# A change to a kernel

A Trainium2 kernel in raw Bass. Each change is traced through the code before it is run; then its result is given, and at the end why.

## The inputs

From the reference program:

~~~python
D_MODEL = 1024
BATCH = 1
SEQ = 512
DEPTH = 1
CHUNK = 64
PLE_DIM = 256
SB_HEADS = 8
SB_HEAD_DIM = 64
SB_WIDTH = SB_HEADS * SB_HEAD_DIM
SGU_GROUPS = 8
SGU_WIDTH = 512
SGU_GROUP_DIM = SGU_WIDTH // SGU_GROUPS
SGU_BLOCK = 128
QBLK = 128
N_EXPERTS = 32
TOP_K = 4
D_EXPERT = 1024
SWIGLU_ALPHA = 1.702
SWIGLU_LIMIT = 7.0
MOE_BLOCK = 128
EPS = 1e-6
SPLITS = (SB_WIDTH, SB_WIDTH, SB_WIDTH, SGU_WIDTH, SGU_WIDTH, D_MODEL, D_MODEL)
IN_COLS = sum(SPLITS)
kernel_name = 'hybrid_stickbreak_sgu_moe_block'
_drawn_inputs = setup_inputs
def setup_inputs(seed: int = 0) -> dict:
    key = jax.random.key(seed)
    ks = jax.random.split(key, 24)
    f32 = jnp.float32
    nrm = lambda k, shape, s: jax.random.normal(k, shape, f32) * s
    gain = lambda k, shape: 1.0 + 0.02 * jax.random.normal(k, shape, f32)
    return {
        'x': jax.random.normal(ks[0], (BATCH, SEQ, D_MODEL), f32),
        'p': jax.random.normal(ks[1], (DEPTH, BATCH, SEQ, PLE_DIM), f32),
        'g_mix': gain(ks[2], (DEPTH, D_MODEL)),
        'w_in': nrm(ks[3], (DEPTH, D_MODEL, IN_COLS), D_MODEL ** -0.5),
        'w_out_a': nrm(ks[4], (DEPTH, SB_WIDTH, D_MODEL), SB_WIDTH ** -0.5),
        'w_out_b': nrm(ks[5], (DEPTH, SGU_WIDTH, D_MODEL), SGU_WIDTH ** -0.5),
        'w_out': nrm(ks[6], (DEPTH, D_MODEL, D_MODEL), D_MODEL ** -0.5),
        'sgu_norm': gain(ks[7], (DEPTH, SGU_WIDTH)),
        'sgu_w': nrm(ks[8], (DEPTH, SGU_GROUPS, SGU_BLOCK, SGU_BLOCK), SGU_BLOCK ** -0.5),
        'sgu_b': 1.0 + 0.02 * jax.random.normal(ks[9], (DEPTH, SGU_GROUPS, SGU_BLOCK), f32),
        'g_moe': gain(ks[10], (DEPTH, D_MODEL)),
        'w_router': nrm(ks[11], (DEPTH, D_MODEL, N_EXPERTS), D_MODEL ** -0.5),
        'b_router': nrm(ks[12], (DEPTH, N_EXPERTS), 0.01),
        'w1': nrm(ks[13], (DEPTH, N_EXPERTS, D_MODEL, 2 * D_EXPERT), D_MODEL ** -0.5),
        'b1': nrm(ks[14], (DEPTH, N_EXPERTS, 2 * D_EXPERT), 0.02),
        'w2': nrm(ks[15], (DEPTH, N_EXPERTS, D_EXPERT, D_MODEL), D_EXPERT ** -0.5),
        'b2': nrm(ks[16], (DEPTH, N_EXPERTS, D_MODEL), 0.02),
        'g_ple': gain(ks[17], (DEPTH, D_MODEL)),
        'w_ple_gate': nrm(ks[18], (DEPTH, D_MODEL, D_MODEL), D_MODEL ** -0.5),
        'w_ple_proj': nrm(ks[19], (DEPTH, PLE_DIM, D_MODEL), PLE_DIM ** -0.5),
        'g_final': gain(ks[20], (D_MODEL,)),
    }
def setup_inputs(seed=0):
    import zlib
    import numpy as np
    out = dict(_drawn_inputs(seed))
    spreads = {}
    factors = {'b1': 6.145, 'b2': 7.048, 'g_ple': 45.33, 'g_final': 8.691}
    for name, (base, spread) in spreads.items():
        noise = np.random.default_rng([zlib.crc32(name.encode()), seed]).standard_normal(out[name].shape)
        drawn = base * np.exp(spread * noise) if base else spread * noise
        out[name] = jnp.asarray(drawn.astype(out[name].dtype))
    for name, factor in factors.items():
        out[name] = (out[name] * factor).astype(out[name].dtype)
    return out
~~~

## The kernel

This version passes the check below. Parts that the changes do not touch are left out, as marked.

~~~python
from contextlib import ExitStack
import concourse.bass as bass
from concourse import mybir
ALU = mybir.AluOpType
ACT = mybir.ActivationFunctionType
F32 = mybir.dt.float32
BF16 = mybir.dt.bfloat16
I32 = mybir.dt.int32
U32 = mybir.dt.uint32
AX_X = mybir.AxisListType.X
P = 128
EPS = 1e-6
SWIGLU_ALPHA = 1.702
SWIGLU_LIMIT = 7.0
TOP_K = 4
SLOTS = 64
SGU_CHUNK = 64
def hybrid_block(nc, x, p, g_mix, w_in, w_out_a, w_out_b, w_out, sgu_norm, sgu_w, sgu_b, g_moe, w_router,
                 b_router, w1, b1, w2, b2, g_ple, w_ple_gate, w_ple_proj, g_final, out, dbg=None):
    T, D = x.shape[1], x.shape[2]
    NT = T // P
    KD = D // P
    WIDTH = w_out_a.shape[1]
    KW = WIDTH // P
    HD = 64
    HP = WIDTH // (2 * HD)
    GROUPS = sgu_w.shape[1]
    E = w_router.shape[2]
    DE = w2.shape[2]
    PLE = p.shape[3]
    KP = PLE // P
    MAX_BLOCKS = (E * (SLOTS - 1) + T * TOP_K) // SLOTS
    NG = MAX_BLOCKS + 1
    ROWS = T + SLOTS
    CH = KD * WIDTH
    assert CH == 4096 and D == 1024 and DE == 1024 and NT == 4 and E == 32
    with ExitStack() as ctx:
        def sb(name, shape, dt=F32):
            return ctx.enter_context(nc.sbuf_tensor(name, shape, dt))
        def sem(name):
            return ctx.enter_context(nc.semaphore(name))
        c_rows = nc.dram_tensor("c_rows", (T, D), F32).ap()
        acc_rows = nc.dram_tensor("acc_rows", (ROWS, D), F32).ap()
        pp_rows = nc.dram_tensor("pp_rows", (T, D), F32).ap()
# ... lines 45 to 47 left out
        def chunk(i, lo=0, n=CH):
            return arena[:, i * CH + lo:i * CH + lo + n]
# ... lines 50 to 88 left out
        small = sb("small", [P, 64])
# ... lines 90 to 100 left out
        side_i = sb("side_i", [P, E + 1], I32)
        perm_i = sb("perm_i", [P, E + 1], I32)
        g_idx = sb("g_idx", [SLOTS, 1], I32)
        s_idx = sb("s_idx", [P, 1], I32)
# ... lines 105 to 107 left out
        ATT = (NT + 3 + 2 + 1) * P
# ... lines 109 to 127 left out
        heavy = sb("heavy", [P, 6, E])
        n_heavy = sb("n_heavy", [P, 8])
        zeros_e = sb("zeros_e", [P, E])
        posm = sb("posm", [P, NT, E])
        pos = sb("pos", [P, NT * TOP_K])
        pos_i = sb("pos_i", [P, 3, NT * TOP_K], I32)
        pos_f = lg[:, 0, 0:2 * NT * TOP_K].rearrange("p (a j) -> p a j", a=2)
        load_i = pos_i[:, :, :].rearrange("p a j -> p (a j)")[:, 0:E]
        tab_t = mask[:, :, :].rearrange("p (a t) e -> p a (t e)", a=2)
        ps = ctx.enter_context(nc.psum_tensor("ps", [P, 8, 512], F32))
        place_sums = ps[:, 1, 0:3 * E + 1]
        s = {n: sem(n) for n in (
            "g_mix_in", "small_in", "g_bc_in", "wm_in", "bias_in", "x_again", "const_dve", "const_pool", "ident_ok",
            "sq_done", "rms_ok", "sqrt_done", "xn_ok", "xT_tr", "aT_act", "aT_dve", "wm_tr", "wmT_ok",
            "unit_done", "evac_act", "evac_dve", "z_done", "tri_done",
            "abs_ok", "ln_ok", "exp_ok", "sp_ok", "sp_masked", "w_ok", "w_masked",
            "ln_stats", "ln_std", "vs_ok", "ob_ok", "ob_tmp", "merged_ok", "oa_ok",
            "h_ok", "h_sq", "h_var", "h_std", "c_ok", "c_tr", "cT_ok", "logit_done", "c_written", "acc_done",
            "top_ok", "gexp_ok", "mask_ok", "rank_done", "route_ok", "place_ok", "place_done", "table_done", "first_ok", "tables_ok",
            "dve_step", "act_step", "pool_step", "bias_ok",
            "tx_done", "xg_in", "xT_ok", "hA_done", "hB_done", "glu_ok", "sig_ok", "act_ok",
            "tA_done", "actT_ok", "mm2lo_done", "y_done", "y_ok", "y_free", "sel_ok", "moe_step", "tx_turn", "dma_turn", "load_turn",
            "p_in", "p_tr", "pT_ok", "pp_done", "pp_ok", "pp_written", "pp_in", "t_sq", "t_var", "t_std", "t_rec",
            "h_tr", "hT_act", "hT_dve",
            "pg_done", "pg_sig", "h2_ok", "f_sq", "f_var", "f_std", "out_ok", "out_written",
        )}
        w1_in = [sem(f"w1_in_{j}") for j in range(4)]
        w2lo_in = [sem(f"w2lo_in_{j}") for j in range(2)]
        w2hi_in = [sem(f"w2hi_in_{j}") for j in range(2)]
        x_in = [sem(f"x_in_{t}") for t in range(NT)]
        ring_in = {c: sem(f"ring_in_{c}") for c in (2, 3, 6, 7)}
        GROUP_BUF = {"q": 2, "k": 3, "v": 6, "vs": 7, "u": 2, "ga0": 3, "ga1": 6, "gb0": 7, "gb1": 2,
                     "woa": 3, "wob": 2, "wo0": 7, "wo1": 6}
        LOAD_ORDER = ["q", "k", "v", "vs", "u", "ga0", "ga1", "gb0", "gb1", "woa", "wo1", "wo0", "wob"]
        COLS = {"q": 0, "k": 1, "v": 2, "u": 3, "vs": 4, "ga0": 5, "ga1": 6, "gb0": 7, "gb1": 8}
        fill = [(g, j) for g in ("vs", "u", "ga0", "ga1", "gb0", "gb1") for j in range(4)]
        units = [(g, j) for g in ("q", "k", "v") for j in range(4)]
        pe_plan = [("unit", u) for u in units]
        PER = len(fill) // HP // 2
        for hp in range(HP):
# ... lines 168 to 176 left out
        pe_plan += [("unit", ("woa", j)) for j in range(KD)] + [("unit", ("wob", j)) for j in range(KD)]
        units = [a for k, a in pe_plan if k == "unit"]
        MIX_UNITS = len(units)
        units += [("wo", j) for j in range(2 * NT)]
        ON_ACT = ("q", "v", "vs", "u", "ga0", "ga1", "gb0", "gb1", "out")
        evac_of, counts = {}, {"evac_act": 0, "evac_dve": 0}
        for u in units:
            e = "evac_act" if u[0] in ON_ACT else "evac_dve"
            counts[e] += 1
            evac_of[u] = (e, counts[e])
        unit_no = {u: i + 1 for i, u in enumerate(units)}
        def unit_bank(u):
            return ps[:, 6 + (unit_no[u] - 1) % 2, :]
        last_unit = {g: (g, 3) for g in COLS} | {"woa": ("woa", KD - 1), "wob": ("wob", KD - 1)}
        ring_count = {}
        seen = {c: 0 for c in ring_in}
        prev_in_buf, last_of = {}, {}
        for g in LOAD_ORDER:
            c = GROUP_BUF[g]
            seen[c] += 1
            ring_count[g] = 16 * seen[c]
            prev_in_buf[g] = last_of.get(c)
            last_of[c] = g
        def tr_bank(t):
            return 6 * (t % 2)
        def logit_ps(t):
            return ps[:, 3 if t == NT - 1 else 2, t * E:(t + 1) * E]
        def ring_wait(eng, g):
            eng.wait_ge(ring_in[GROUP_BUF[g]], ring_count[g])
        OFF = {0: 0, 1: 512, 3: 896, 2: 1024}
        w_in_v = w_in[0].rearrange("(k p) n -> p k n", p=P)
        def ring_view(g, k=KD):
            return chunk(GROUP_BUF[g]).rearrange("p (k n) -> p k n", k=k)
        x_v = x[0].rearrange("(t p) d -> p t d", p=P)
        out_v = out[0].rearrange("(t p) d -> p t d", p=P)
        w1_v = w1[0].rearrange("e (k p) n -> p e k n", p=P)
        w2_v = w2[0].rearrange("e (k p) n -> p e k n", p=P)
        wproj = chunk(10, 0, 2048).rearrange("p (k n) -> p k n", k=KP)
        p_sb = chunk(10, 2048, 1024).rearrange("p (t c) -> p t c", t=NT)
        pT = chunk(10, 3072, 1024).rearrange("p (k t) -> p k t", k=KP)
        pp_out = chunk(7).rearrange("p (t n) -> p t n", t=NT)
        wg = w1_buf[:, 0, 0]
        pp = chunk(8).rearrange("p (t n) -> p t n", t=NT)
        gf_bc = chunk(2, 0, 1024)
        hf = chunk(4).rearrange("p (t c) -> p t c", t=NT)
        hT = [chunk(5, 1024 * t, 1024).rearrange("p (k t) -> p k t", k=KD) for t in range(NT)]
        outs_sb = chunk(6).rearrange("p (t c) -> p t c", t=NT)
        sg = [chunk(7, 1024 * i, 1024) for i in range(2)]
        wg_in = [sem(f"wg_in_{n}") for n in range(2)]
        acc_in = [sem(f"acc_in_{t}") for t in range(NT)]
        block = ctx.enter_context(nc.Block())
        @block.sync
        def _(sp):
            def load_group(g):
# ... lines 231 to 234 left out
                elif g in ("woa", "wob"):
                    w = w_out_a if g == "woa" else w_out_b
                    src = w[0].rearrange("(k p) n -> p k n", p=P)
                else:
                    n = int(g[2])
                    src = w_out[0].rearrange("(k p) n -> p k n", p=P)[:, 4 * n:4 * n + 4, :]
# ... lines 241 to 244 left out
            with nc.allow_non_contiguous_dma(reason="gains by feature on partitions: 20 kB once"):
                sp.dma_start(g_mix_c[:], g_mix[0].rearrange("(k p) -> p k", p=P)).then_inc(s["g_mix_in"], 16)
            load_group(LOAD_ORDER[0])
            with nc.allow_non_contiguous_dma(reason="gains by feature on partitions: 20 kB once"):
                sp.dma_start(sgu_g_c[:], sgu_norm[0].rearrange("(k p) -> p k", p=P)).then_inc(s["small_in"], 16)
                sp.dma_start(g_ple_c[:], g_ple[0].rearrange("(k p) -> p k", p=P)).then_inc(s["small_in"], 16)
            for j in range(GROUPS):
                sp.dma_start(sgu_b_bc[64 * (j % 2):64 * (j % 2) + 64, j // 2, :],
                             sgu_b[0, j:j + 1, :].to_broadcast([64, P])).then_inc(s["small_in"], 16)
            sp.dma_start(b_router_bc[:], b_router[0:1, :].to_broadcast([P, E])).then_inc(s["small_in"], 16)
            sp.dma_start(w_router_sb[:], w_router[0].rearrange("(k p) e -> p k e", p=P)).then_inc(s["small_in"], 16)
            sp.dma_start(wm_raw, sgu_w[0].rearrange("g t s -> t g s")).then_inc(s["wm_in"], 16)
            for g in LOAD_ORDER[1:4]:
                load_group(g)
            sp.dma_start(g_moe_bc[:], g_moe[0:1, :].to_broadcast([P, D])).then_inc(s["g_bc_in"], 16)
            for i in range(3):
                sp.dma_start(bias_f32[32 * i:32 * i + 32, 0:2 * DE], b1[0]).then_inc(s["bias_in"], 16)
                sp.dma_start(bias_f32[32 * i:32 * i + 32, 2 * DE:3 * DE], b2[0]).then_inc(s["bias_in"], 16)
            for g in LOAD_ORDER[4:-1]:
                load_group(g)
            sp.wait_ge(s["unit_done"], unit_no[("out", HP - 1)])
            for t in range(NT):
                sp.dma_start(xs[:, t, :], x_v[:, t, :]).then_inc(s["x_again"], 16)
            load_group(LOAD_ORDER[-1])
            sp.wait_ge(s["ob_ok"], GROUPS // 2)
            sp.dma_start(wproj, w_ple_proj[0].rearrange("(k p) n -> p k n", p=P)).then_inc(s["p_in"], 16)
            sp.dma_start(p_sb, p[0, 0].rearrange("(t p) d -> p t d", p=P)).then_inc(s["p_in"], 16)
            def arrival(j, n):
                if j < 8:
                    return w1_in[j % 4], 16 * (2 * n + j // 4 + 1)
                return (w2lo_in if j < 10 else w2hi_in)[j % 2], 16 * (n + 1)
            def load_piece(j, e, side):
                k = slice(2 * (j % 4), 2 * (j % 4) + 2)
                if j < 8:
                    dst = w1_buf[:, side, j // 4, k, :]
                    src = w1_v[:, e, k, DE * (j // 4):DE * (j // 4 + 1)]
                else:
                    h2 = slice(2 * (j % 2), 2 * (j % 2) + 2)
                    dst = w2lo_buf[:, side, h2, :] if j < 10 else w2hi_buf[:, h2, :]
                    src = w2_v[:, e, 2 * (j - 8):2 * (j - 8) + 2, :]
                sp.dma_start(dst, src).then_inc(arrival(j, 0)[0], 16)
            def load_first(js, e, ahead=3):
                for i, j in enumerate(js):
                    if i >= ahead:
                        sp.wait_ge(*arrival(js[i - ahead], e))
                    load_piece(j, e, e)
            sp.wait_ge(s["merged_ok"], KD)
            sp.wait_ge(s["unit_done"], unit_no[("wob", KD - 1)])
            load_first(range(10), 0)
            sp.wait_ge(s["unit_done"], len(units))
            load_first((0, 1, 4, 5), 1, 2)
            sp.wait_ge(s["acc_done"], 16 * (NT + 1))
            sp.wait_ge(s["c_ok"], NT)
            load_first((2, 3), 1)
            for t in range(NT):
                sp.wait_ge(s["pp_ok"], t + 1)
                sp.dma_start(pp_rows_v[:, t, :], pp_out[:, t, :]).then_inc(s["pp_written"], 16)
            sp.wait_ge(s["xg_in"], 16)
            sp.wait_ge(s["pp_written"], 16 * NT)
            sp.wait_ge(s["tables_ok"], 1)
            load_first(range(6, 10), 1)
            first_expert = sp.value_load(perm_i[0:1, 0:1], min_val=0, max_val=1)
            for j in (10, 11):
                load_piece(j, first_expert, None)
            with sp.Fori(2, E) as pos_:
                two_back = sp.value_load(cum_i[0:1, bass.ds(pos_ - 1, 1)], min_val=1, max_val=MAX_BLOCKS)
                last_expert = sp.value_load(perm_i[0:1, bass.ds(pos_ - 1, 1)], min_val=0, max_val=E - 1)
                expert = sp.value_load(perm_i[0:1, bass.ds(pos_, 1)], min_val=0, max_val=E - 1)
                side = sp.value_load(side_i[0:1, bass.ds(pos_, 1)], min_val=0, max_val=1)
                AT = 4
                order = [(j, pos_) for j in range(AT)] + [(j, pos_ - 1) for j in (10, 11)] + \
                    [(j, pos_) for j in range(AT, 10)]
                seq = [(j, p_ - 1) for j, p_ in order[-3:]] + order
                for i, (j, p_) in enumerate(order):
                    if j == 0:
                        sp.wait_ge(s["hA_done"], two_back)
# ... lines 321 to 324 left out
                    elif j == 10:
                        sp.wait_ge(s["y_done"], two_back)
                    sp.wait_ge(*arrival(*seq[i]))
                    sp.sem_inc(s["load_turn"], 1)
                    load_piece(j, expert if j < 10 else last_expert, side)
            last_expert = sp.value_load(perm_i[0:1, E - 1:E], min_val=0, max_val=E - 1)
            one_back = sp.value_load(cum_i[0:1, E - 1:E], min_val=1, max_val=MAX_BLOCKS)
            sp.wait_ge(s["y_done"], one_back)
            sp.sem_inc(s["load_turn"], 1)
            for j in (10, 11):
                load_piece(j, last_expert, None)
            nb = sp.value_load(cum_i[0:1, E:E + 1], min_val=1, max_val=MAX_BLOCKS)
            wg_v = w_ple_gate[0].rearrange("(k p) n -> p k n", p=P)
            sp.wait_ge(s["hA_done"], nb)
# ... lines 339 to 353 left out
        def _(pe):
            def wait_unit_bank(u):
                n = unit_no[u]
                if n > 2:
                    e, c = evac_of[units[n - 3]]
                    pe.wait_ge(s[e], c)
            pe.wait_ge(s["ident_ok"], 1)
            for t in range(NT):
                pe.wait_ge(s["xn_ok"], t + 1)
                for k in range(KD):
                    last = pe.transpose(ps[:, k, t * P:(t + 1) * P], xs[:, t, k * P:(k + 1) * P], ident[:, :])
            last.then_inc(s["xT_tr"], 1)
            pe.wait_ge(s["aT_act"], KD // 2)
            pe.wait_ge(s["aT_dve"], KD // 2)
            def product_T(u, w, j, rhs, nk):
                for k in range(nk):
                    last = pe.matmul(unit_bank(u), w[:, k, j * P:(j + 1) * P], rhs[:, k, :],
                                     start=(k == 0), stop=(k == nk - 1))
                return last
            def unit(u):
                g, j = u
                wait_unit_bank(u)
                if g in ("q", "k", "u", "ga0", "ga1", "gb0", "gb1"):
                    if j == 0:
                        ring_wait(pe, g)
                    last = product_T(u, ring_view(g), j, aT, KD)
                elif g in ("v", "vs"):
                    if j == 0:
                        ring_wait(pe, g)
                    w = ring_view(g)
                    for k in range(KD):
                        last = pe.matmul(unit_bank(u), aT[:, k, j * P:(j + 1) * P], w[:, k, :],
                                         start=(k == 0), stop=(k == KD - 1))
                elif g == "out":
                    pe.wait_ge(s["w_masked"], 2 * (j + 1))
                    for t in range(NT):
                        for i in range(2):
                            last = pe.matmul(unit_bank(u)[HD * i:HD * i + HD, t * P:],
                                             v[:, t, (2 * j + i) * HD:(2 * j + i + 1) * HD],
                                             att_e[i][:, OFF[t]:OFF[t] + (NT - t) * P],
                                             start=(t == 0), stop=(t == NT - 1), skip_group_check=True)
                elif g == "sv":
                    pe.wait_ge(s["vs_ok"], NT)
                    pe.wait_ge(s["wmT_ok"], 1)
                    for t in range(NT):
                        for i in range(2):
                            last = pe.matmul(unit_bank(u)[64 * i:64 * i + 64, t * P:(t + 1) * P],
                                             vs[:, t, (2 * j + i) * 64:(2 * j + i + 1) * 64],
                                             wmT[:, 2 * j + i, :], start=True, stop=True, skip_group_check=True)
                elif g == "woa":
                    if j == 0:
                        ring_wait(pe, g)
                        e, c = evac_of[("out", HP - 1)]
                        pe.wait_ge(s[e], c)
                    last = product_T(u, ring_view(g, KW), j, oaT, KW)
                elif g == "wob":
                    if j == 0:
                        ring_wait(pe, g)
                        pe.wait_ge(s["ob_ok"], GROUPS // 2)
                    last = product_T(u, ring_view(g, KW), j, obT, KW)
                else:
                    t, n = j // 2, j % 2
                    if j == 0:
                        ring_wait(pe, "wo0")
                        ring_wait(pe, "wo1")
                        pe.wait_ge(s["merged_ok"], KD)
                    for k in range(KD):
                        last = pe.matmul(unit_bank(u), merged[:, k, t * P:(t + 1) * P],
                                         ring_view(f"wo{k // 4}", 4)[:, k % 4, n * 512:(n + 1) * 512],
                                         start=(k == 0), stop=(k == KD - 1))
                last.then_inc(s["unit_done"], 1)
            for kind, a in pe_plan:
                if kind == "unit":
                    unit(a)
                    if a == ("q", 3):
                        pe.wait_ge(s["wm_in"], 16)
                        for g in range(GROUPS):
                            last = pe.transpose(ps[:, g // 4, (g % 4) * P:(g % 4 + 1) * P], wm_raw[:, g, :], ident[:, :])
# ... lines 432 to 466 left out
            def c_transposes(t):
                pe.wait_ge(s["c_ok"], t + 1)
                for k in range(KD):
                    last = pe.transpose(ps[:, k // 4, (k % 4) * P:(k % 4 + 1) * P], xs[:, t, k * P:(k + 1) * P],
                                        ident[:, :])
                last.then_inc(s["c_tr"], 1)
            def logits(t):
                pe.wait_ge(s["cT_ok"], t + 1)
                for k in range(KD):
                    last = pe.matmul(logit_ps(t), cT[:, k, :], w_router_sb[:, k, :],
                                     start=(k == 0), stop=(k == KD - 1))
                last.then_inc(s["logit_done"], 1)
# ... lines 479 to 500 left out
            for t in range(NT):
                for t2 in range(t + 1):
                    pe.matmul(ps[:, 2, t * E:(t + 1) * E], (upper_b if t2 == t else ones_b)[:, :], mask_b[:, t2, :],
                              start=(t2 == 0), stop=(t2 == t))
            for t in range(NT):
                last = pe.matmul(ps[:, 2, NT * E:(NT + 1) * E], ones_b[:, :], mask_b[:, t, :],
                                 start=(t == 0), stop=(t == NT - 1))
            last.then_inc(s["rank_done"], 1)
            def projection(t, n):
                if n == 0 and t > 1:
                    pe.wait_ge(s["pp_ok"], t - 1)
                for k in range(KP):
                    last = pe.matmul(ps[:, 4 + 2 * (t % 2) + n, :], pT[:, k, t * P:(t + 1) * P],
                                     wproj[:, k, n * 512:(n + 1) * 512], start=(k == 0), stop=(k == KP - 1))
                if n == 1:
                    last.then_inc(s["pp_done"], 1)
            def table(t):
                pe.wait_ge(s["route_ok"], t + 1)
                for j in range(TOP_K * t, TOP_K * t + TOP_K):
                    for half in range(2):
                        last = pe.matmul(ps[64 * half:64 * half + 64, 0, 0:2 * NG], route[:, j, 0:SLOTS],
                                         route[:, j, SLOTS:SLOTS + 2 * NG], start=(j == 0),
                                         stop=(j == NT * TOP_K - 1), skip_group_check=True)
                return last
            pe.wait_ge(s["pT_ok"], 1)
            projection(0, 0)
            projection(0, 1)
            projection(1, 0)
            pe.wait_ge(s["place_ok"], 1)
            pe.matmul(place_sums, neg1[0:E, :], place_terms[0:E, :], start=True, stop=True).then_inc(s["place_done"], 1)
            projection(1, 1)
            projection(2, 0)
            projection(2, 1)
            table(0)
            projection(3, 0)
            table(1)
            projection(3, 1)
            table(2)
            table(3).then_inc(s["table_done"], 1)
            def x_transposes():
                for k in range(KD):
                    last = pe.transpose(ps[:, 3, k * SLOTS:(k + 1) * SLOTS], xg[0:SLOTS, k * P:(k + 1) * P],
                                        ident[0:SLOTS, 0:SLOTS])
                last.then_inc(s["tx_done"], 1)
            def act_transposes(g, b):
                pe.wait_ge(s["act_ok"], 2 * g + b + 1)
                for c in range(2):
                    last = pe.transpose(ps[:, 4 + b, c * P:(c + 1) * P], glu[:, b, c * P:(c + 1) * P], ident[:, :])
                last.then_inc(s["tA_done"], 1)
            def experts_block(g, e, n_load, side):
                pe.wait_ge(s["sel_ok"], e + 1)
                pe.wait_ge(s["xT_ok"], g + 1)
                for b in range(2):
# ... lines 554 to 557 left out
                    for k in range(KD):
                        if b == 1 and k == 4:
                            act_transposes(g, 0)
                        if k % 2 == 0:
                            pe.wait_ge(w1_in[k // 2], 32 * n_load + 16 * (b + 1))
                        for half in range(2):
                            last = pe.matmul(ps[64 * half:64 * half + 64, b, :], xT[:, k, :],
                                             w1_buf[:, side, b, k, 512 * half:512 * half + 512],
                                             start=False, stop=(k == KD - 1), skip_group_check=True)
                    last.then_inc(s["hA_done" if b == 0 else "hB_done"], 1)
                pe.wait_ge(s["xg_in"], 16 * g + 32)
                pe.sem_inc(s["tx_turn"], 1)
                x_transposes()
                pe.wait_ge(s["y_ok"], g + 1)
                for half in range(2):
                    col = 2 * DE + 512 * half
                    pe.matmul(ps[64 * half:64 * half + 64, 2, :], sel_cur[:, side, :],
                              bias_sb[:, col:col + 512], start=True, stop=False, skip_group_check=True)
                for b in range(2):
                    pe.wait_ge(s["actT_ok"], 2 * g + b + 1)
                    w2 = (w2lo_buf[:, side], w2hi_buf)[b]
                    for k in range(4):
                        if b == 0 and k == 2:
                            act_transposes(g, 1)
                        if k % 2 == 0:
                            if b == 0:
                                pe.wait_ge(w2lo_in[k // 2], 16 * n_load + 16)
                            else:
                                pe.wait_ge(w2hi_in[k // 2], 16 * e + 16)
                        for half in range(2):
                            last = pe.matmul(ps[64 * half:64 * half + 64, 2, :],
                                             actT[:, b, k % 2, 64 * (k // 2):64 * (k // 2) + 64],
                                             w2[:, k, 512 * half:512 * half + 512],
                                             start=False, stop=(b == 1 and k == 3), skip_group_check=True)
                    last.then_inc(s["mm2lo_done" if b == 0 else "y_done"], 1)
            def expert(e, before_first):
                first = pe.value_load(cum_i[0:1, bass.ds(e, 1)], min_val=0, max_val=MAX_BLOCKS)
                end = pe.value_load(cum_i[0:1, bass.ds(e + 1, 1)], min_val=1, max_val=MAX_BLOCKS)
                n_load = pe.value_load(load_i[0:1, bass.ds(e, 1)], min_val=0, max_val=E - 1)
                side = pe.value_load(side_i[0:1, bass.ds(e, 1)], min_val=0, max_val=1)
                before_first()
                with pe.If(side == 0):
                    with pe.Fori(first, end) as g:
                        experts_block(g, e, n_load, 0)
                with pe.Else():
                    with pe.Fori(first, end) as g:
                        experts_block(g, e, n_load, 1)
            def first_transposes():
                pe.wait_ge(s["xg_in"], 16)
                x_transposes()
            pe.wait_ge(s["tables_ok"], 1)
            expert(0, first_transposes)
            with pe.Fori(1, E) as e:
                expert(e, lambda: None)
            def h_transposes(t):
                pe.wait_ge(acc_in[t], 16)
                if t > 1:
                    pe.wait_ge(s["hT_act"], t - 1)
                    pe.wait_ge(s["hT_dve"], t - 1)
                for k in range(KD):
                    last = pe.transpose(ps[:, tr_bank(t) + k // 4, (k % 4) * P:(k % 4 + 1) * P],
                                        hf[:, t, k * P:(k + 1) * P], ident[:, :])
                last.then_inc(s["h_tr"], 1)
            def gate(t):
                pe.wait_ge(s["hT_act"], t + 1)
                pe.wait_ge(s["hT_dve"], t + 1)
                for n in range(2):
                    if t == 0:
                        pe.wait_ge(wg_in[n], 16)
                    if t:
                        pe.wait_ge(s["pg_sig"], 2 * (t - 1) + n + 1)
                    for k in range(KD):
                        last = pe.matmul(ps[:, 2 + n, :], hT[t][:, k, :], wg[:, k, n * 512:(n + 1) * 512],
                                         start=(k == 0), stop=(k == KD - 1))
                    last.then_inc(s["pg_done"], 1)
            h_transposes(0)
            for t in range(NT):
                if t + 1 < NT:
                    h_transposes(t + 1)
                gate(t)
        @block.scalar
        def _(act):
            for t in range(NT):
                act.wait_ge(x_in[t], 16)
                act.activation(junk, xs[:, t, :], ACT.Square, accum_out=small[:, t:t + 1]).then_inc(s["sq_done"], 1)
                act.wait_ge(s["rms_ok"], t + 1)
                act.activation(small[:, 4 + t:5 + t], small[:, 4 + t:5 + t], ACT.Sqrt).then_inc(s["sqrt_done"], 1)
            act.wait_ge(s["g_mix_in"], 16)
            act.wait_ge(s["xT_tr"], 1)
            for k in range(0, KD, 2):
                act.activation(aT[:, k, :], ps[:, k, :], ACT.Copy, scale=g_mix_c[:, k:k + 1]).then_inc(s["aT_act"], 1)
            def evac(u):
                g, j = u
                act.wait_ge(s["unit_done"], unit_no[u])
                bank = unit_bank(u)
                if g == "q":
                    ins = act.activation(qT[:, j, :], bank, ACT.Copy, scale=float(HD) ** -0.5)
                elif g == "v":
                    ins = act.activation(v[:, j, :], bank, ACT.Copy)
                elif g == "out":
                    ins = act.activation(oaT[:, j, :], bank, ACT.Copy)
                elif g == "vs":
                    ins = act.activation(vs[:, j, :], bank, ACT.Gelu_apprx_tanh)
                elif g == "u":
                    ins = act.activation(uT[:, j, :], bank, ACT.Gelu_apprx_tanh)
                else:
                    if g == "gb0" and j == 0:
                        act.wait_ge(s["bias_ok"], 1)
                    dst = gateA if g[1] == "a" else gateB
                    ins = act.activation(dst[:, 4 * int(g[2]) + j, :], bank, ACT.Exp, scale=-1.0)
                ins.then_inc(s["evac_act"], 1)
            for kind, a in pe_plan:
# ... lines 670 to 688 left out
                elif kind == "ln":
                    act.wait_ge(s["ln_stats"], 1)
                    act.activation(small[:, 12:16], small[:, 8:12], ACT.Sqrt).then_inc(s["ln_std"], 1)
            def square_h(t):
                act.wait_ge(s["h_ok"], 2 * (t + 1))
                act.activation(ps[:, 4:6, :].rearrange("p b n -> p (b n)"), h[:, t, :], ACT.Square,
                               accum_out=small[:, 20 + t:21 + t]).then_inc(s["h_sq"], 1)
                act.wait_ge(s["h_var"], t + 1)
                act.activation(small[:, 28 + t:29 + t], small[:, 24 + t:25 + t], ACT.Sqrt).then_inc(s["h_std"], 1)
            def cT_copy(t):
                act.wait_ge(s["c_tr"], t + 1)
                act.activation(cT[:, :, :].rearrange("p k t -> p (k t)"), ps[:, 0:2, :].rearrange("p b n -> p (b n)"),
                               ACT.Copy).then_inc(s["cT_ok"], 1)
# ... lines 702 to 722 left out
            def x_copy():
                act.activation(xT[:, :, :].rearrange("p k s -> p (k s)"), ps[:, 3, :], ACT.Copy).then_inc(s["xT_ok"], 1)
            act.wait_ge(s["tx_done"], 1)
            x_copy()
            n_all = act.value_load(cum_i[0:1, E:E + 1], min_val=1, max_val=MAX_BLOCKS)
            with act.Fori(0, n_all) as g:
                for b in range(2):
# ... lines 730 to 737 left out
            def hT_copy(t):
                act.wait_ge(s["h_tr"], t + 1)
                for k in range(KD // 2):
                    last = act.activation(hT[t][:, k, :], ps[:, tr_bank(t), k * P:(k + 1) * P], ACT.Copy,
                                          scale=g_ple_c[:, k:k + 1])
                last.then_inc(s["hT_act"], 1)
            hT_copy(0)
            hT_copy(1)
            for t in range(NT):
# ... lines 747 to 749 left out
                act.activation(ps[:, 4:6, :].rearrange("p b n -> p (b n)"), hf[:, t, :], ACT.Square,
                               accum_out=small[:, 32 + t:33 + t]).then_inc(s["t_sq"], 1)
            act.wait_ge(s["t_var"], 1)
            act.activation(small[:, 40:40 + NT], small[:, 36:36 + NT], ACT.Sqrt).then_inc(s["t_std"], 1)
            act.wait_ge(s["t_rec"], 1)
            for t in range(NT):
                for n in range(2):
                    act.wait_ge(s["pg_done"], 2 * t + n + 1)
                    act.activation(sg[t % 2][:, 512 * n:512 * n + 512], ps[:, 2 + n, :], ACT.Sigmoid,
                                   scale=small[:, 32 + t:33 + t]).then_inc(s["pg_sig"], 1)
                    if n == 0 and t + 2 < NT:
                        hT_copy(t + 2)
                if t == NT - 1:
                    act.activation(small[:, 56:57], small[:, 36:37], ACT.Sqrt)
                for n in range(2):
                    act.wait_ge(s["h2_ok"], 2 * t + n + 1)
                    act.activation(ps[:, 4 + n, :], hf[:, t, 512 * n:512 * n + 512], ACT.Square,
                                   accum_out=small[:, 44 + 2 * n:45 + 2 * n]).then_inc(s["f_sq"], 1)
                act.wait_ge(s["f_var"], t + 1)
                act.activation(small[:, 52 + t:53 + t], small[:, 48 + t:49 + t], ACT.Sqrt).then_inc(s["f_std"], 1)
        @block.vector
        def _(dve):
            done = [0]
            def link(ins):
                done[0] += 1
                ins.then_inc(s["dve_step"], 1)
                dve.wait_ge(s["dve_step"], done[0])
            link(dve.memset(zeros_e[:], 0.0))
            for t in range(NT):
                dve.wait_ge(s["sq_done"], t + 1)
                dve.tensor_scalar(small[:, 4 + t:5 + t], small[:, t:t + 1], 1.0 / D, EPS, ALU.mult,
                                  ALU.add).then_inc(s["rms_ok"], 1)
                dve.wait_ge(s["sqrt_done"], t + 1)
                link(dve.reciprocal(small[:, 16 + t:17 + t], small[:, 4 + t:5 + t]))
                dve.tensor_scalar(xs[:, t, :], xs[:, t, :], small[:, 16 + t:17 + t], None,
                                  ALU.mult).then_inc(s["xn_ok"], 1)
            dve.wait_ge(s["g_mix_in"], 16)
            dve.wait_ge(s["xT_tr"], 1)
            for k in range(1, KD, 2):
                dve.tensor_scalar(aT[:, k, :], ps[:, k, :], g_mix_c[:, k:k + 1], None, ALU.mult).then_inc(s["aT_dve"], 1)
            dve.wait_ge(s["small_in"], 16 * (4 + GROUPS))
            dve.wait_ge(s["wm_tr"], 1)
            link(dve.tensor_copy(wmT[:, :, :].rearrange("p g t -> p (g t)"),
                                 ps[:, 0:2, :].rearrange("p b n -> p (b n)")))
            dve.memset(wmT[SGU_CHUNK:P, :, 0:SGU_CHUNK], 0.0).then_inc(s["wmT_ok"], 1)
            def evac(u):
                g, j = u
                dve.wait_ge(s["unit_done"], unit_no[u])
                bank = unit_bank(u)
                if g == "k":
                    dve.tensor_copy(kT[:, j, :], bank).then_inc(s["evac_dve"], 1)
                elif g == "sv":
                    b3 = bank.rearrange("p (t n) -> p t n", t=NT)
                    bias = sgu_b_bc[:, j:j + 1, :].to_broadcast([P, NT, P])
                    link(dve.scalar_tensor_tensor(out=b3, in0=b3, scalar=sgu_g_c[:, j:j + 1], in1=bias,
                                                  op0=ALU.mult, op1=ALU.add))
                    e, c = evac_of[("u", j)]
                    dve.wait_ge(s[e], c)
                    link(dve.tensor_tensor(obT[:, j, :], bank, uT[:, j, :], ALU.mult))
                    dve.sem_inc(s["ob_ok"], 1)
                    dve.sem_inc(s["evac_dve"], 1)
                elif g in ("woa", "wob"):
                    gt = gateA if g == "woa" else gateB
                    link(dve.tensor_tensor(gt[:, j, :], gt[:, j, :], bank, ALU.mult))
                    dve.sem_inc(s["evac_dve"], 1)
                    if g == "wob":
                        dve.tensor_tensor(merged[:, j, :], gateA[:, j, :], gateB[:, j, :],
                                          ALU.add).then_inc(s["merged_ok"], 1)
            def sigmoid(u):
                g, j = u
                e, c = evac_of[u]
                dve.wait_ge(s[e], c)
                gt = (gateA if g[1] == "a" else gateB)[:, 4 * int(g[2]) + j, :]
                link(dve.tensor_scalar(gt, gt, 1.0, None, ALU.add))
                link(dve.reciprocal(gt, gt))
            for kind, a in pe_plan:
# ... lines 826 to 829 left out
                elif kind == "unit" and a == ("vs", 3):
                    dve.wait_ge(s["evac_act"], evac_of[a][1])
                    for t in range(NT):
                        link(dve.bn_stats(bn6[:, t, :], vs[:, t, :]))
                        link(dve.bn_aggr(bn2[:, t, :], bn6[:, t, :]))
                    dve.tensor_scalar(small[:, 8:12], bn2[:, :, 1], EPS, None, ALU.add).then_inc(s["ln_stats"], 1)
                elif kind == "ln":
                    dve.wait_ge(s["ln_std"], 1)
                    link(dve.reciprocal(small[:, 56:60], small[:, 12:16]))
                    for t in range(NT):
                        dve.tensor_scalar(vs[:, t, :], vs[:, t, :], bn2[:, t, 0:1], small[:, 56 + t:57 + t],
                                          ALU.subtract, ALU.mult).then_inc(s["vs_ok"], 1)
                elif kind == "z":
                    zs = [ps[:, 3 * i:3 * i + 3, :].rearrange("p b n -> p (b n)")[:, 0:ATT] for i in range(2)]
                    for i in range(2):
                        dve.wait_ge(s["ln_ok"], 2 * a + i + 1)
                        dve.scalar_tensor_tensor(out=att_s[i], in0=zs[i], scalar=0.0, in1=att_e[i],
                                                 op0=ALU.max, op1=ALU.add).then_inc(s["sp_ok"], 1)
            dve.wait_ge(s["x_again"], 16 * NT)
            dve.wait_ge(s["g_bc_in"], 16)
            for t in range(NT):
                for n in range(2):
# ... lines 852 to 862 left out
                dve.scalar_tensor_tensor(out=xs[:, t, :], in0=h[:, t, :], scalar=small[:, 60 + t % 2:61 + t % 2],
                                         in1=g_moe_bc[:, :], op0=ALU.mult, op1=ALU.mult).then_inc(s["c_ok"], 1)
            dve.wait_ge(s["const_pool"], 1)
            link(dve.tensor_copy(iota_f[:, :], iota_i[:, :]))
            for ts in (range(NT - 1), range(NT - 1, NT)):
# ... lines 868 to 874 left out
                link(last)
                dve.tensor_scalar(nmax[:, sl], top_v[:, sl, 0], -1.0, None, ALU.mult).then_inc(s["top_ok"], 1)
                for t in ts:
                    last = dve.max_index(top_i[:, t, :], top_v[:, t, :], lg[:, t, :])
# ... lines 879 to 946 left out
            for t in range(NT):
# ... lines 948 to 954 left out
                link(dve.tensor_tensor(route[:, ks, SLOTS + NG:SLOTS + 2 * NG], hot,
                                       gates[:, t, :].unsqueeze(2).to_broadcast(shape), ALU.mult))
                dve.tensor_scalar(hot, hot, tok1_f[:, t:t + 1], None, ALU.mult).then_inc(s["route_ok"], 1)
            dve.tensor_scalar(cum_i[:, :], place_sums[:, E:2 * E + 1], -1.0, None, ALU.mult)
            link(dve.tensor_scalar(cum_f[:, 0:E], place_sums[:, 2 * E + 1:3 * E + 1], -1.0, -1.0, ALU.mult, ALU.add))
# ... lines 960 to 975 left out
            STEPS = 10
            def experts_block(g):
                for b in range(2):
                    hh = ps[:, b, :].rearrange("p (n two) -> p n two", two=2)
                    dve.wait_ge(s["hA_done" if b == 0 else "hB_done"], g + 1)
                    dve.tensor_scalar(glu[:, b, :], hh[:, :, 0], SWIGLU_LIMIT, None, ALU.min).then_inc(s["glu_ok"], 1)
                    dve.tensor_scalar(lin[:, b, :], hh[:, :, 1], SWIGLU_LIMIT, -SWIGLU_LIMIT, ALU.min,
                                      ALU.max).then_inc(s["moe_step"], 1)
# ... lines 984 to 992 left out
            def selector(e):
                side = dve.value_load(side_i[0:1, bass.ds(e, 1)], min_val=0, max_val=1)
                expert = dve.value_load(perm_i[0:1, bass.ds(e, 1)], min_val=0, max_val=E - 1)
                dve.tensor_copy(sel_cur[:, bass.ds(side, 1), :].rearrange("p o s -> p (o s)"),
                                sel_sb[:, bass.ds(expert, 1)].to_broadcast([96, SLOTS])).then_inc(s["sel_ok"], 1)
# ... lines 998 to 1004 left out
            def hT_copy(t):
                dve.wait_ge(s["h_tr"], t + 1)
                for k in range(KD // 2, KD):
                    last = dve.tensor_scalar(hT[t][:, k, :], ps[:, tr_bank(t) + 1, (k % 4) * P:(k % 4 + 1) * P],
                                             g_ple_c[:, k:k + 1], None, ALU.mult)
                last.then_inc(s["hT_dve"], 1)
# ... lines 1011 to 1015 left out
            dve.wait_ge(s["t_std"], 1)
            dve.reciprocal(small[:, 32:32 + NT], small[:, 40:40 + NT]).then_inc(s["t_rec"], 1)
            for t in range(NT):
                if 2 <= t + 1 < NT:
# ... lines 1020 to 1038 left out
        def _(pool):
            done = [0]
            def link(ins):
                done[0] += 1
                ins.then_inc(s["pool_step"], 1)
                pool.wait_ge(s["pool_step"], done[0])
            link(pool.memset(ident[:], 0.0))
            pool.affine_select(out=ident[:], in_=ident[:], pattern=[[-1, P]], compare_op=ALU.not_equal, fill=1.0,
                               base=0, channel_multiplier=1).then_inc(s["ident_ok"], 1)
            pool.memset(neg1[:], -1.0)
            pool.memset(tri[:], -1.0)
# ... lines 1050 to 1068 left out
            pool.sem_inc(s["const_pool"], 1)
            pool.wait_ge(s["bias_in"], 16 * 6)
            link(pool.tensor_copy(bias_sb[:, :], bias_f32[0:96, :]))
            for j in (1, 2):
# ... lines 1073 to 1078 left out
            def mask_diagonals(a):
                for t in range(NT):
                    d = a[:, OFF[t]:OFF[t] + P]
                    last = pool.affine_select(out=d, in_=d, pattern=[[1, P]], compare_op=ALU.is_gt, fill=0.0,
                                              base=0, channel_multiplier=-1)
                return last
# ... lines 1085 to 1102 left out
            def gather():
                pool.indirect_dma_start(out=xg[0:SLOTS, :], out_offset=None, in_=c_rows,
                                        in_offset=bass.IndirectOffsetOnAxis(ap=g_idx[:, 0:1], axis=0),
                                        ).then_inc(s["xg_in"], 16)
# ... lines 1107 to 1111 left out
            def gather_next(g, n):
                pool.wait_ge(s["tx_done"], g + 1)
                pool.tensor_copy(g_idx[:, :], tok_idx[0:SLOTS, bass.ds(g + 1, 1)]).then_inc(s["pool_step"], 1)
                pool.wait_ge(s["pool_step"], base + n)
                pool.sem_inc(s["dma_turn"], 1)
                gather()
            def scatter(g, n):
                pool.wait_ge(s["acc_done"], 16 * g + 16 * (NT + 1))
                pool.tensor_copy(s_idx[:, :], dst_idx[:, bass.ds(g, 1)]).then_inc(s["pool_step"], 1)
                pool.wait_ge(s["pool_step"], base + n)
                pool.wait_ge(s["y_ok"], g + 2)
                pool.sem_inc(s["dma_turn"], 1)
                pool.indirect_dma_start(out=acc_halves, out_offset=bass.IndirectOffsetOnAxis(ap=s_idx[:, 0:1], axis=0),
                                        in_=y_sb[:, :], in_offset=None, compute_op=ALU.add).then_inc(s["acc_done"], 16)
            gather_next(0, 1)
            n_all = pool.value_load(cum_i[0:1, E:E + 1], min_val=E, max_val=MAX_BLOCKS)
# ... lines 1128 to 1131 left out
_INS = ["x", "p", "g_mix", "w_in", "w_out_a", "w_out_b", "w_out", "sgu_norm", "sgu_w", "sgu_b", "g_moe", "w_router",
        "b_router", "w1", "b1", "w2", "b2", "g_ple", "w_ple_gate", "w_ple_proj", "g_final"]
def kernel(**inputs):
# ... lines 1135 to 1140 left out
    for name in _INS:
        a = _np.ascontiguousarray(inputs[name])
        arrays[f"in_{name}_dram"] = a
        args.append(nc.dram_tensor(f"in_{name}_dram", a.shape, _mybir.dt.from_np(a.dtype), kind="ExternalInput").ap())
    shape = inputs["x"].shape
    args.append(nc.dram_tensor("out_0_dram", shape, _mybir.dt.float32, kind="ExternalOutput").ap())
# ... lines 1147 to 1150 left out
~~~

## The check

Each version is built for the chip and then run in the instruction-level simulator with its race detector on. The run must end, and the outputs must be finite and agree with the reference within bounds. A version can fail by a data race, a semaphore race, a deadlock, NaN or inf, wrong values, a read of memory that it has not written, or a refusal by the build. The simulator fills memory that was never written with NaN and refuses most reads of bytes that still belong to an earlier tile.

## Change 1, to the kernel above

~~~diff
--- before.py
+++ after.py
@@ -137,7 +137,7 @@
         ps = ctx.enter_context(nc.psum_tensor("ps", [P, 8, 512], F32))
         place_sums = ps[:, 1, 0:3 * E + 1]
         s = {n: sem(n) for n in (
-            "g_mix_in", "small_in", "g_bc_in", "wm_in", "bias_in", "x_again", "const_dve", "const_pool", "ident_ok",
+            "g_mix_in", "eps_ok", "small_in", "g_bc_in", "wm_in", "bias_in", "x_again", "const_dve", "const_pool", "ident_ok",
             "sq_done", "rms_ok", "sqrt_done", "xn_ok", "xT_tr", "aT_act", "aT_dve", "wm_tr", "wmT_ok",
             "unit_done", "evac_act", "evac_dve", "z_done", "tri_done",
             "abs_ok", "ln_ok", "exp_ok", "sp_ok", "sp_masked", "w_ok", "w_masked",
@@ -197,6 +197,7 @@
             ring_count[g] = 16 * seen[c]
             prev_in_buf[g] = last_of.get(c)
             last_of[c] = g
+        aT_order = [KD - 2, KD - 1] + list(range(KD - 2))
         def tr_bank(t):
             return 6 * (t % 2)
         def logit_ps(t):
@@ -214,7 +215,7 @@
         wproj = chunk(10, 0, 2048).rearrange("p (k n) -> p k n", k=KP)
         p_sb = chunk(10, 2048, 1024).rearrange("p (t c) -> p t c", t=NT)
         pT = chunk(10, 3072, 1024).rearrange("p (k t) -> p k t", k=KP)
-        pp_out = chunk(7).rearrange("p (t n) -> p t n", t=NT)
+        pp_out = chunk(8).rearrange("p (t n) -> p t n", t=NT)
         wg = w1_buf[:, 0, 0]
         pp = chunk(8).rearrange("p (t n) -> p t n", t=NT)
         gf_bc = chunk(2, 0, 1024)
@@ -290,22 +291,25 @@
                     load_piece(j, e, e)
             sp.wait_ge(s["merged_ok"], KD)
             sp.wait_ge(s["unit_done"], unit_no[("wob", KD - 1)])
-            load_first(range(10), 0)
+            load_first(range(8), 0)
             sp.wait_ge(s["unit_done"], len(units))
             load_first((0, 1, 4, 5), 1, 2)
             sp.wait_ge(s["acc_done"], 16 * (NT + 1))
             sp.wait_ge(s["c_ok"], NT)
-            load_first((2, 3), 1)
+            load_first((2, 3, 6, 7), 1, 2)
             for t in range(NT):
                 sp.wait_ge(s["pp_ok"], t + 1)
                 sp.dma_start(pp_rows_v[:, t, :], pp_out[:, t, :]).then_inc(s["pp_written"], 16)
             sp.wait_ge(s["xg_in"], 16)
             sp.wait_ge(s["pp_written"], 16 * NT)
             sp.wait_ge(s["tables_ok"], 1)
-            load_first(range(6, 10), 1)
             first_expert = sp.value_load(perm_i[0:1, 0:1], min_val=0, max_val=1)
-            for j in (10, 11):
-                load_piece(j, first_expert, None)
+            second_expert = sp.value_load(perm_i[0:1, 1:2], min_val=0, max_val=1)
+            for j in (8, 9, 10, 11):
+                load_piece(j, first_expert, first_expert)
+            for j in (8, 9):
+                sp.wait_ge(*arrival(j, 0))
+                load_piece(j, second_expert, second_expert)
             with sp.Fori(2, E) as pos_:
                 two_back = sp.value_load(cum_i[0:1, bass.ds(pos_ - 1, 1)], min_val=1, max_val=MAX_BLOCKS)
                 last_expert = sp.value_load(perm_i[0:1, bass.ds(pos_ - 1, 1)], min_val=0, max_val=E - 1)
@@ -363,12 +367,14 @@
                 for k in range(KD):
                     last = pe.transpose(ps[:, k, t * P:(t + 1) * P], xs[:, t, k * P:(k + 1) * P], ident[:, :])
             last.then_inc(s["xT_tr"], 1)
-            pe.wait_ge(s["aT_act"], KD // 2)
-            pe.wait_ge(s["aT_dve"], KD // 2)
             def product_T(u, w, j, rhs, nk):
-                for k in range(nk):
+                for i, k in enumerate(aT_order if u == units[0] else range(nk)):
+                    if u == units[0]:
+                        if i == 0:
+                            pe.wait_ge(s["aT_dve"], 1)
+                        pe.wait_ge(s["aT_dve" if k % 2 else "aT_act"], i // 2 + 1)
                     last = pe.matmul(unit_bank(u), w[:, k, j * P:(j + 1) * P], rhs[:, k, :],
-                                     start=(k == 0), stop=(k == nk - 1))
+                                     start=(i == 0), stop=(i == nk - 1))
                 return last
             def unit(u):
                 g, j = u
@@ -530,13 +536,13 @@
             pe.matmul(place_sums, neg1[0:E, :], place_terms[0:E, :], start=True, stop=True).then_inc(s["place_done"], 1)
             projection(1, 1)
             projection(2, 0)
+            table(0)
             projection(2, 1)
-            table(0)
-            projection(3, 0)
             table(1)
-            projection(3, 1)
             table(2)
             table(3).then_inc(s["table_done"], 1)
+            projection(3, 0)
+            projection(3, 1)
             def x_transposes():
                 for k in range(KD):
                     last = pe.transpose(ps[:, 3, k * SLOTS:(k + 1) * SLOTS], xg[0:SLOTS, k * P:(k + 1) * P],
@@ -581,7 +587,7 @@
                             act_transposes(g, 1)
                         if k % 2 == 0:
                             if b == 0:
-                                pe.wait_ge(w2lo_in[k // 2], 16 * n_load + 16)
+                                pe.wait_ge(w2lo_in[k // 2], 16 * e + 16)
                             else:
                                 pe.wait_ge(w2hi_in[k // 2], 16 * e + 16)
                         for half in range(2):
@@ -637,6 +643,8 @@
                 gate(t)
         @block.scalar
         def _(act):
+            act.wait_ge(s["eps_ok"], 1)
+            act.activation(small[:, 56:57], small[:, 57:58], ACT.Sqrt)
             for t in range(NT):
                 act.wait_ge(x_in[t], 16)
                 act.activation(junk, xs[:, t, :], ACT.Square, accum_out=small[:, t:t + 1]).then_inc(s["sq_done"], 1)
@@ -644,7 +652,7 @@
                 act.activation(small[:, 4 + t:5 + t], small[:, 4 + t:5 + t], ACT.Sqrt).then_inc(s["sqrt_done"], 1)
             act.wait_ge(s["g_mix_in"], 16)
             act.wait_ge(s["xT_tr"], 1)
-            for k in range(0, KD, 2):
+            for k in aT_order[0::2]:
                 act.activation(aT[:, k, :], ps[:, k, :], ACT.Copy, scale=g_mix_c[:, k:k + 1]).then_inc(s["aT_act"], 1)
             def evac(u):
                 g, j = u
@@ -774,6 +782,7 @@
                 done[0] += 1
                 ins.then_inc(s["dve_step"], 1)
                 dve.wait_ge(s["dve_step"], done[0])
+            dve.memset(small[:, 57:58], 1.0).then_inc(s["eps_ok"], 1)
             link(dve.memset(zeros_e[:], 0.0))
             for t in range(NT):
                 dve.wait_ge(s["sq_done"], t + 1)
@@ -785,7 +794,7 @@
                                   ALU.mult).then_inc(s["xn_ok"], 1)
             dve.wait_ge(s["g_mix_in"], 16)
             dve.wait_ge(s["xT_tr"], 1)
-            for k in range(1, KD, 2):
+            for k in aT_order[1::2]:
                 dve.tensor_scalar(aT[:, k, :], ps[:, k, :], g_mix_c[:, k:k + 1], None, ALU.mult).then_inc(s["aT_dve"], 1)
             dve.wait_ge(s["small_in"], 16 * (4 + GROUPS))
             dve.wait_ge(s["wm_tr"], 1)
~~~

### Trace

1. Hunks in order.
- Semaphore `eps_ok` is added.
- `aT_order` = [6,7,0,1,2,3,4,5].
- `pp_out` moves from arena chunk 7 to chunk 8.
- SP: the first preload shrinks from pieces 0-9 to 0-7. Pieces 6,7 of expert 1 join `(2, 3, 6, 7)` with ahead 2. Pieces 8,9 for both preloaded experts come after `tables_ok`, with register `second_expert`.
- PE: the two full aT waits go, and `product_T` waits per k for the first unit.
- PE: `table` and `projection` calls are reordered (banks 0 and 4-7).
- PE: the `w2lo_in` threshold changes from `n_load` to `e`.
- ACT: a Sqrt of small column 57 into column 56 is added, and its aT copies follow the new order.
- DVE: a memset of column 57 is added, and its aT copies follow the new order.

2. Semaphore space. The `s` list now has 102 names. The lists add 4+2+2+4+4 and then 2+4, which gives 124. They fit in the 256 on the core, of which some are reserved.

3. aT. ACT runs k = 6,0,2,4 and DVE runs k = 7,1,3,5. Each copy increments by one. For unit ("q",0), `i // 2 + 1` gives:
- i=0, k=6: aT_act>=1
- i=1, k=7: aT_dve>=1
- i=2, k=0: aT_act>=2
- i=3, k=1: aT_dve>=2
- i=6, k=4: aT_act>=4
- i=7, k=5: aT_dve>=4

Every slice read has been written. `start=(i == 0)` lands on k=6 and `stop` on k=5, so the group opens once and closes once.

4. Does the first unit overwrite a bank that a copy still reads? Unit 1 writes bank 6 and unit 2 writes bank 7. Bank 6 holds transposed k=6, drained by ACT's first copy, and aT_act>=1 comes before the first matmul. Bank 7 is drained by DVE's first copy, and aT_dve>=1 is waited even earlier. While PE writes bank 6, the copies read banks 0-5. Later units follow the completed 4/4 waits, as do the wm transposes into banks 0 and 1. No collision remains.

5. The Sqrt on ACT. Column 57 is written by `dve.memset(small[:, 57:58], 1.0)` with `eps_ok`, and ACT waits for 1. Column 56 is next written by `dve.reciprocal(small[:, 56:60], ...)` after `ln_std`. That semaphore is incremented by a much later ACT instruction, and the skill page on PSUM calls the ScalarE queue strict FIFO. The same edge covers DVE's overwrite of column 57 after ACT's read. Nobody uses column 56's junk value.

6. Pieces 8 and 9. `first_expert` is 0 or 1, because only experts 0 and 1 are preloaded while the loop starts at position 2. So perm[1] is the other one, and `max_val=1` holds. Side equals expert number for both, since w1 is placed with `load_piece(j, e, e)`. A register side in `w2lo_buf[:, side, h2, :]` has the form the loop already uses.

7. Counts on w2lo_in. Position 0's loads raise each semaphore to 16. `sp.wait_ge(*arrival(j, 0))` waits for 16 before position 1's load, which raises it to 32. PE waits 16*0+16=16 at e=0 and 32 at e=1. At e=2 the loop's load makes it 48, and PE waits 48. At e=31, 512 equals 32 loads. With perm[0]=1 the old n_load threshold would not match position order, but the new one does. w1 keeps expert order and keeps `n_load`, so it stays consistent.

8. Loop entry. For pos_=2, `seq` waits for (7,1): w1_in[3]>=64. Its pieces are (3,0), (7,0), (3,1) and (7,1), giving 64. The waits for (8,1) and (9,1) ask for 32, which is reached. There is no starvation.

9. w1_in sharing. `load_first(range(8), 0)` waits for pieces 0..4 only, since i=7 waits for js[4]. The old range(10) also waited for 5 and 6. Then piece (1,1) is issued on w1_in[1] with (5,0) never explicitly waited. Can PE's wait for 32 be met by the wrong piece? The skill's DMA page says issue order is not completion order, and that two DMAs in flight on one semaphore may fill the count early. So on the chip this margin is thinner.

10. How new is that pattern? In the version that passed, (3,1) on w1_in[3] followed (7,0), whose own arrival was never waited. Likewise (0,2) followed (4,1) with (7,1) waited. In both cases the last intervening wait was for a later piece of the same SP queue. Here the last wait before (1,1) is for (4,0), an earlier piece, so the case is somewhat weaker. Between them stands `unit_done` >= len(units), sixteen units of eight matmuls, which only gives time. Later, SP's wait for arrival(1,1)=48 needs both increments. This stays open as a possible semaphore race.

11. The move of `pp_out`. Views chunk(7) and chunk(8) are printed, but the placement of `w1_buf` and `w2lo_buf` is left out. The old waits suggest w1 side 1 k4-7 of b=1 in chunk 7 (after pp_written) and w2lo side 0 in chunk 8. The new order agrees: pieces 6,7 no longer wait for pp, while 8,9 wait for `pp_written` 64. Under that placement chunk 8 was free at merged_ok plus wob, and pp copies follow PE's projections, which come after those units. The later `pp` load uses chunk 8 after the experts.

12. Table and projection. Tables accumulate in bank 0, columns 0-127, and projections use banks 4-7, so the interleaving does not disturb a group. `projection(3, 0)` still waits pp_ok>=2. table(3) now needs route_ok 4 before pp_done 4. The copier of pp is on left-out lines. The printed route lines show no pp wait, so no cycle appears. SP's pp_ok waits precede nothing that route needs.

13. Weighing. Step 9 is the only printed weakness and the riskiest new overlap; w1_in[1] is observed by SP at 48 before (5,1), and all these loads sit on one queue, as did the near-identical overlaps that the earlier version survived. Bank 6 is closed by aT_act>=1. The forecast is a pass, with a semaphore race as the main alternative.

Verdict before the run: it passes the check (chance of passing: 64 in 100).

### Result

The version passed the check.

## Why change 1 passed

A near version failed with a data race:

~~~text
PsumBankConflict: PSUM bank conflict (core 0): PE WRITE(ps) and the earlier Activation READ(ps) both use PSUM bank 6, partitions 0-31, and nothing orders them: the earlier instruction is Activation instruction #13 and engine PE is only synchronized with Activation instructions through #10.
Prior Instruction I-2109 : ACT Activation out=[dt.float32@arena_set+3072:[[45056, 128], [1, 512]]] in=[dt.float32@ps_set+3072:[[4096, 128], [1, 512]], 0, dt.float32@g_mix_c_set+6:[[8, 128], [1, 1]], 0] func=ActivationFunctionType.Copy  update:S[aT_act]++1
[cut]
~~~

From that version to this one (the hunks that bear on the fault; 4 others are left out):

~~~diff
--- before.py
+++ after.py
@@ -198,4 +198,5 @@
             prev_in_buf[g] = last_of.get(c)
             last_of[c] = g
+        aT_order = [KD - 2, KD - 1] + list(range(KD - 2))
         def tr_bank(t):
             return 6 * (t % 2)
@@ -365,9 +369,11 @@
             last.then_inc(s["xT_tr"], 1)
             def product_T(u, w, j, rhs, nk):
-                for k in range(nk):
+                for i, k in enumerate(aT_order if u == units[0] else range(nk)):
                     if u == units[0]:
-                        pe.wait_ge(s["aT_dve" if k % 2 else "aT_act"], k // 2 + 1)
+                        if i == 0:
+                            pe.wait_ge(s["aT_dve"], 1)
+                        pe.wait_ge(s["aT_dve" if k % 2 else "aT_act"], i // 2 + 1)
                     last = pe.matmul(unit_bank(u), w[:, k, j * P:(j + 1) * P], rhs[:, k, :],
-                                     start=(k == 0), stop=(k == nk - 1))
+                                     start=(i == 0), stop=(i == nk - 1))
                 return last
             def unit(u):
@@ -647,5 +653,5 @@
             act.wait_ge(s["g_mix_in"], 16)
             act.wait_ge(s["xT_tr"], 1)
-            for k in range(0, KD, 2):
+            for k in aT_order[0::2]:
                 act.activation(aT[:, k, :], ps[:, k, :], ACT.Copy, scale=g_mix_c[:, k:k + 1]).then_inc(s["aT_act"], 1)
             def evac(u):
@@ -789,5 +795,5 @@
             dve.wait_ge(s["g_mix_in"], 16)
             dve.wait_ge(s["xT_tr"], 1)
-            for k in range(1, KD, 2):
+            for k in aT_order[1::2]:
                 dve.tensor_scalar(aT[:, k, :], ps[:, k, :], g_mix_c[:, k:k + 1], None, ALU.mult).then_inc(s["aT_dve"], 1)
             dve.wait_ge(s["small_in"], 16 * (4 + GROUPS))
~~~

The easiest place to break is the first unit. The change drops PE's two full `KD // 2` waits, and `unit_bank(u)` for unit 1 is `ps[:, 6, :]`, which still holds transposed slice k=6.

`aT_order` puts 6 and 7 first, and ACT copies `aT_order[0::2]`, so its first increment of `aT_act` drains bank 6. PE's wait at i=0, `i // 2 + 1` = 1, then covers exactly that copy. `start=(i == 0)` opens the group on the same matmul.

The near version also removed the full waits but kept k = 0, 2, 4, 6 and waited `k // 2 + 1`. Its first matmul wrote bank 6 after `aT_act` 1. One warm-up Sqrt and eight Square/Sqrt activations make the k=0 copy #10 and the k=6 copy #13. The message agrees: PE is synchronized through #10, the read is #13, and `ps_set+3072` is 6 × 512.

The deciding rule is in the message and in the PSUM skill page: two engines on one bank and quadrant must be ordered. By that page the near version would risk `PSUM_COLLISION` on a chip (not run).

The trace in hindsight. Step 4 decided it, with step 3's table of waits.

False: step 2, "102 names" and "gives 124". The tuple holds 103, and with 16 and 6 more the total is 125, still under the 256 on the core, of which some are reserved. Step 10, "sixteen units of eight matmuls": `range(2 * NT)` gives eight `wo` units between the two SP waits.

Steps 6, 7 (for `n_load`), 11 and part of 12 rest on left-out lines; step 11's buffer placement is a guess.

Step 9's doubt stands in the passing version: piece (1,1) shares `w1_in[1]` with (5,0), whose arrival SP had not waited for when it issued (1,1). The simulator reported no race. The DMA skill page warns of two DMAs in flight on one semaphore, and one queue does not order them, so the chip question stays open (not run).

To carry over. When a full wait on PSUM copies is split into per-slice waits, check which bank the first matmul overwrites and that its first wait covers the copy draining that bank, not only the copy that produces its operand.
